# A change to a kernel

A Trainium2 kernel in raw Bass. Each change is traced through the code before it is run; then its result is given, and at the end why.

## The inputs

From the reference program:

~~~python
D_MODEL = 1024
BATCH = 1
SEQ = 1024
DEPTH = 1
DEC_BATCH = 8
DEC_SEQ = 4
PAST_LEN = 2048
PAGE_SIZE = 128
HEAD_DIM = 64
ATTN_HEADS = D_MODEL // HEAD_DIM
KV_HEADS = ATTN_HEADS // 4
GQA_GROUP = ATTN_HEADS // KV_HEADS
WINDOW = 128
N_BUCKETS = 32
MAX_DISTANCE = 128
RET_HEADS = 4
RET_DV = D_MODEL // RET_HEADS
RET_DK = RET_DV // 2
RET_CHUNK = 128
ROPE_BASE = 10000.0
IN_WIDTH = (ATTN_HEADS + 2 * KV_HEADS) * HEAD_DIM + RET_HEADS * (2 * RET_DK + 2 * RET_DV) + 2 * D_MODEL
N_GROUPS = 4
EXPERTS_PER_GROUP = 8
N_EXPERTS = N_GROUPS * EXPERTS_PER_GROUP
TOP_K = 2
EXPERT_FF = D_MODEL // 2
MOE_BLOCK = 128
NORM_EPS = 1e-6
NEG_INF = -1e30
kernel_name = 'hybrid_swa_sink_retention_hmoe_step'
_drawn_inputs = setup_inputs
def setup_inputs(seed: int = 0) -> dict:
    key = jax.random.key(seed)
    ks = jax.random.split(key, 24)
    def nrm(k, shape, scale):
        return jax.random.normal(k, shape, jnp.float32) * scale
    attn_w = ATTN_HEADS * HEAD_DIM
    ret_w = RET_HEADS * RET_DV
    return {
        'x_prompt': nrm(ks[0], (BATCH, SEQ, D_MODEL), 1.0),
        'x_sample': nrm(ks[1], (DEC_BATCH, DEC_SEQ, D_MODEL), 1.0),
        'cache_k': nrm(ks[2], (DEPTH, DEC_BATCH, WINDOW, KV_HEADS, HEAD_DIM), 1.0),
        'cache_v': nrm(ks[3], (DEPTH, DEC_BATCH, WINDOW, KV_HEADS, HEAD_DIM), 1.0),
        'state_ret': nrm(ks[4], (DEPTH, DEC_BATCH, RET_HEADS, RET_DK, RET_DV), 0.3),
        'norm_mix': 1.0 + nrm(ks[5], (DEPTH, D_MODEL), 0.02),
        'w_in': nrm(ks[6], (DEPTH, D_MODEL, IN_WIDTH), D_MODEL ** -0.5),
        'attn_sink': nrm(ks[7], (DEPTH, ATTN_HEADS), 0.5),
        'rel_bias': nrm(ks[8], (N_BUCKETS, ATTN_HEADS), 0.5),
        'w_branch_attn': nrm(ks[9], (DEPTH, attn_w, D_MODEL), attn_w ** -0.5),
        'w_branch_ret': nrm(ks[10], (DEPTH, ret_w, D_MODEL), ret_w ** -0.5),
        'w_out': nrm(ks[11], (DEPTH, D_MODEL, D_MODEL), D_MODEL ** -0.5),
        'norm_ffn': 1.0 + nrm(ks[12], (DEPTH, D_MODEL), 0.02),
        'w_router_group': nrm(ks[13], (DEPTH, D_MODEL, N_GROUPS), D_MODEL ** -0.5),
        'b_router_group': nrm(ks[14], (DEPTH, N_GROUPS), 0.01),
        'w_router_expert': nrm(ks[15], (DEPTH, D_MODEL, N_EXPERTS), D_MODEL ** -0.5),
        'b_router_expert': nrm(ks[16], (DEPTH, N_EXPERTS), 0.01),
        'w_gate': nrm(ks[17], (DEPTH, N_EXPERTS, D_MODEL, EXPERT_FF), D_MODEL ** -0.5),
        'w_up': nrm(ks[18], (DEPTH, N_EXPERTS, D_MODEL, EXPERT_FF), D_MODEL ** -0.5),
        'w_down': nrm(ks[19], (DEPTH, N_EXPERTS, EXPERT_FF, D_MODEL), EXPERT_FF ** -0.5),
        'norm_final': 1.0 + nrm(ks[20], (D_MODEL,), 0.02),
    }
def setup_inputs(seed=0):
    import zlib
    import numpy as np
    out = dict(_drawn_inputs(seed))
    spreads = {}
    factors = {'attn_sink': 8.0, 'b_router_expert': 4.257, 'norm_final': 2.948}
    for name, (base, spread) in spreads.items():
        noise = np.random.default_rng([zlib.crc32(name.encode()), seed]).standard_normal(out[name].shape)
        drawn = base * np.exp(spread * noise) if base else spread * noise
        out[name] = __import__('jax').numpy.asarray(drawn.astype(out[name].dtype))
    for name, factor in factors.items():
        out[name] = (out[name] * factor).astype(out[name].dtype)
    return out
~~~

## The kernel

This version passes the check below. Parts that the changes do not touch are left out, as marked.

~~~python
import math
from collections import namedtuple
from contextlib import ExitStack
import numpy as np
import concourse.bass as bass
from concourse import mybir
F32 = mybir.dt.float32
F32R = mybir.dt.float32r
I32 = mybir.dt.int32
U32 = mybir.dt.uint32
ACT = mybir.ActivationFunctionType
ALU = mybir.AluOpType
AX = mybir.AxisListType.X
ds = bass.ds
P = 128
D = 1024
KT = D // P
SEQ = 1024
NB = SEQ // P
DB, DL = 8, 4
NS = DB * DL
T = SEQ + NS
NT = NB + 1
TG = T // 3
HD = 64
KVH, GQA = 4, 4
HEADS = KVH * GQA
WINDOW = 128
BUCKETS = 32
SKEW = 3 * P
# ... lines 31 to 36 left out
C_QR, C_KR, C_VR, C_GR, C_GA, C_GRT = 1536, 2048, 2560, 3584, 4608, 5632
NG, EPG = 4, 8
# ... lines 39 to 119 left out
def t_layout_product(pe, banks, w, x, ready=None):
    for k in range(KT):
        if ready:
            ready(k)
        for n, (a, b) in enumerate(((0, 0), (0, 1), (1, 0))):
            for g in range(3):
                mm = pe.matmul(banks[g][:, 0:TG], w[a][:, k, :], x[b][:, k, g * TG:(g + 1) * TG],
                               start=(k == 0 and n == 0), stop=(k == KT - 1 and n == 2))
    return mm
# ... lines 129 to 135 stand in the diff
        sp.dma_start(ch.raw[:, slot], src).then_inc(ch.w_sems[stage][slot], 16)
class BiasTables:
    def __init__(self, ch, sb):
        self.relb = sb("n_relb", [BUCKETS, HEADS])
        self.hot = sb("n_skewhot", [BUCKETS, SKEW])
        self.mask = sb("n_skewmask", [HEADS, SKEW])
        self.shot = sb("n_samphot", [BUCKETS, DL, P + NS])
        self.smask = sb("n_sampmask", [P, P + NS])
        self.sinkhot = sb("n_sinkhot", [HEADS, KVH, P])
        self.sinkcol = sb("n_sinkcol", [HEADS, 1])
# ... lines 146 to 148 left out
def stage_front(nc, ch):
# ... lines 150 to 152 left out
    turned, hi_done, lo_done, ident_in = sem("n_turned"), sem("n_hi"), sem("n_lo"), sem("n_ident")
    w_in, w_hi, w_lo, kv_mm, k_out, v_out, zeroed = (
# ... lines 155 to 157 left out
    q_hi, q_lo, q_mm, q_out = sem("nq_hi"), sem("nq_lo"), sem("nq_mm"), sem("nq_out")
    kd_done, kt_turned, kt_done = sem("nk_kd"), sem("nk_turned"), sem("nk_out")
    XB = 3
    with ExitStack() as st:
        sb = ch.sbuf(st)
# ... lines 163 to 168 left out
        raw = lambda q: pieces(ch.raw[:, q] if q < 3 else raw3)
# ... lines 170 to 175 left out
        wH, wL = sb("kv_wH", [P, KT, 4 * P], F32R), sb("kv_wL", [P, KT, 4 * P], F32R)
# ... lines 177 to 182 left out
                def load(t):
                    m, s = rows_of(t), t % XB
                    if t >= XB:
                        sp.wait_ge(scale_done, t - XB + 1)
                    sp.dma_start(xb[0:m, s, :], ch.x_sample if t == NB else ch.x_prompt[t * P:(t + 1) * P, :]).then_inc(x_in[s], 16)
# ... lines 188 to 424 left out
def stage_attention(nc, ch):
    sem = ch.sem
    w_in, stored = ch.w_sems["attention"], sem("a_stored")
    bias_in, ck_in, cv_in = [ch.bias0_in, sem("a_bias1")], sem("a_ck"), sem("a_cv")
    kd_done, vd_done, kt_turned, kt_done = sem("a_kd"), sem("a_vd"), sem("a_ktt"), sem("a_kt")
    hi_done, lo_done, q_mm, q_out = sem("a_hi"), sem("a_lo"), sem("a_qmm"), sem("a_qout")
    s_mm, s_sum, m_red, nm_done, d_done = sem("a_smm"), sem("a_ssum"), sem("a_mred"), sem("a_nm"), sem("a_d")
    p_exp, sink_exp, den_done, rcp_done, p_norm = sem("a_pexp"), sem("a_sexp"), sem("a_den"), sem("a_rcp"), sem("a_pnorm")
    p_turned, pt_hi, pt_lo, o_mm, o_out = sem("a_pt"), sem("a_pth"), sem("a_ptl"), sem("a_omm"), sem("a_oout")
# ... lines 434 to 437 left out
    CK = 4
    QG = T // CK
# ... lines 440 to 442 left out
    NBLK = KVH * NB
    READY = {0: 5, 2: 6, 4: 7, 6: 8}
    projected = lambda c, k: 2 * CK * c + k
    with ExitStack() as st:
        sb = ch.sbuf(st)
        raw = ch.raw
# ... lines 449 to 467 stand in the diff
            return S2[m // NB == KVH - 1] if m % 3 == 2 else S01[:, m % 3]
        def s_bank(g):
            return banks[g % 2][:, (g // 2) * 2 * P:(g // 2 + 1) * 2 * P]
        q_bank = lambda k: banks[2 + k % 2]
        def cols_of(m):
            return slice(P, 2 * P) if m % NB == 0 else slice(0, 2 * P)
        with nc.Block() as block:
# ... lines 475 to 482 stand in the diff
                    for a in range(P // COPIES):
                        sp.dma_start(bias[c % 2][a * COPIES:(a + 1) * COPIES], ch.skew_read[a][:, c * GQA:(c + 1) * GQA, :]).then_inc(bias_in[c % 2], 16)
                def cached_keys(c):
                    sp.wait_ge(z_mm, c * Z_PER)
                    for b in range(DB):
                        for o in range(2):
                            sp.dma_start(cKV[:, b, o, :], ch.cache_k[b, :, c * HD:(c + 1) * HD]).then_inc(ck_in, 16)
                def cached_values(c):
                    sp.wait_ge(z_mm, c * Z_PER + 3)
                    for b in range(DB):
                        for o in range(2):
                            sp.dma_start(cKV[:, b, o, :], ch.cache_v[b, :, c * HD:(c + 1) * HD]).then_inc(cv_in, 16)
                cached_keys(0)
                biases(1)
                sp.dma_start(ch.new_k_prompt, ch.K[:, NB - 1, :]).then_inc(stored, 16)
# ... lines 498 to 504 stand in the diff
                        for b in range(DB):
                            sp.dma_start(ch.new_k_sample[b, WINDOW - DL:WINDOW, :], ch.K[b * DL:(b + 1) * DL, NB, :]).then_inc(stored, 16)
                            sp.dma_start(ch.new_v_sample[b, WINDOW - DL:WINDOW, :], ch.V[b * DL:(b + 1) * DL, NB, :]).then_inc(stored, 16)
                    if c + 1 < KVH:
# ... lines 509 to 516 stand in the diff
            @block.gpsimd
            def _(pool):
                def keys(c, q):
# ... lines 520 to 523 left out
                    tiles = slice(q * 4, min(q * 4 + 4, NT))
                    n = tiles.stop - tiles.start
                    pool.tensor_copy(Kd[:, 0:n], ch.K[:, tiles, c * HD:(c + 1) * HD].rearrange("p n (o d) -> p n o d", o=1)
                                     .broadcast_to([P, n, 2, HD])).then_inc(kd_done, 1)
                def values(c):
                    if c:
                        pool.wait_ge(z_mm, c * Z_PER)
                    pool.tensor_copy(Vd[:], ch.V[0:NS, NB, c * HD:(c + 1) * HD].rearrange("p (o d) -> p o d", o=1)
                                     .broadcast_to([NS, 2, HD])).then_inc(vd_done, 1)
# ... lines 533 to 551 left out
            def _(act):
                def split_hi(c, f):
                    act.wait_ge(w_in[f], c * 16 + 16)
                    if c >= 2:
                        act.wait_ge(q_mm, projected(c - 2, (f + 1) * CK))
                    act.activation(wH[:, f], raw[:, f], ACT.Copy).then_inc(hi_done, 1)
# ... lines 558 to 564 stand in the diff
                    act.activation(out[:, c * 2:c * 2 + 2, n * P:(n + 1) * P],
                                   banks[6][:, 0:2 * P].rearrange("p (f i) -> p f i", f=2), ACT.Copy).then_inc(o_out, 1)
                def exps(m):
                    S, s, w = scores_of(m), m % 3, cols_of(m)
                    act.wait_ge(nm_done, m + 1)
                    for g in range(GQA):
                        ins = act.activation(S[:, g, w], S[:, g, w], ACT.Exp, bias=nm[:, s, g:g + 1], accum_out=rs[:, s, g:g + 1])
                    ins.then_inc(p_exp, 1)
                    act.wait_ge(d_done, m + 1)
                    act.activation(es[:, s, :], dd[:, s, :], ACT.Exp).then_inc(sink_exp, 1)
                def turned_copy(m):
                    act.wait_ge(p_turned, 2 * m + 1)
                    act.activation(PT[:, 0], banks[4][:].rearrange("p (g i) -> p g i", g=GQA), ACT.Copy).then_inc(pt_hi, 1)
                def sampled(c, step):
# ... lines 579 to 581 left out
                    if step == 3:
                        act.activation(ZT[:, 0, :], b7[:, 0:P], ACT.Copy)
                        act.activation(ZT[0:NS, 1, :], b7[0:NS, P:2 * P], ACT.Copy).then_inc(z_out, 1)
                def sampled_exp(c):
                    act.wait_ge(z_nm, c + 1)
                    act.activation(Z[:], Z[:], ACT.Exp, bias=zs[:, 0:1], accum_out=zs[:, 1:2]).then_inc(z_exp, 1)
                    act.wait_ge(z_d, c + 1)
                    act.activation(zs[:, 3:4], zs[:, 2:3], ACT.Exp).then_inc(z_sexp, 1)
                split_hi(1, 0)
                exps(0)
                for c in range(KVH):
                    for n in range(NB):
                        m = c * NB + n
                        if m + 1 < NBLK:
                            exps(m + 1)
# ... lines 597 to 609 stand in the diff
            def _(dve):
                def split_lo(c, f):
                    dve.wait_ge(hi_done, (c - 1) * 2 + f + 1)
                    dve.tensor_tensor(wL[:, f], raw[:, f], wH[:, f].bitcast(F32), ALU.subtract).then_inc(lo_done, 1)
                def keys(c, q):
                    dve.wait_ge(kt_turned, (c - 1) * 3 + q + 1)
                    w = 4 * P if q < 2 else NS
                    dve.tensor_copy(kT[:, q * 4 * P:q * 4 * P + w], b7[:, 0:w]).then_inc(kt_done, 1)
                def biased(m):
# ... lines 619 to 622 left out
                    if m >= 3:
                        dve.wait_ge(p_turned, 2 * (m - 2))
# ... lines 625 to 693 left out
                for c in range(KVH):
                    for n in range(NB):
# ... lines 696 to 703 left out
                        if m + 2 < NBLK:
# ... lines 705 to 708 left out
                            sampled_scores(c)
                        if n == 3:
# ... lines 711 to 719 stand in the diff
                def turn_keys(c, q):
                    pe.wait_ge(kd_done, (c - 1) * 3 + q + 1)
# ... lines 722 to 724 left out
                    for t in tiles:
                        at = t - q * 4
                        tr = pe.transpose(b7[:, at * P:(at + 1) * P], Kd[:, at].rearrange("p o d -> p (o d)"), ch.ident[:])
                    tr.then_inc(kt_turned, 1)
                def scores(m):
                    c, b = divmod(m, NB)
                    if m:
                        pe.wait_ge(s_sum, m)
# ... lines 733 to 741 left out
                def weigh(m):
                    c, n = divmod(m, NB)
                    pe.wait_ge(pt_hi, m + 1)
                    pe.wait_ge(pt_lo, m + 1)
                    pe.wait_ge(o_out, m)
                    for kb in range(0 if n else 1, 2):
                        for par in range(2):
                            mm = pe.matmul(banks[6][par * HD:(par + 1) * HD, 0:2 * P], ch.V[:, n - 1 + kb, c * HD:(c + 1) * HD],
                                           PT[:, kb, 2 * par:2 * par + 2].rearrange("p f i -> p (f i)"), start=(kb == (0 if n else 1)), stop=(kb == 1))
                    mm.then_inc(o_mm, 1)
                def chunk(c, k):
                    f, g = divmod(k, CK)
                    if projected(c, k) >= 2:
                        pe.wait_ge(q_out, projected(c, k) - 1)
                    pe.wait_ge(lo_done, c * 2 + f + 1)
                    for kk in range(KT):
                        cols = slice(g * QG, (g + 1) * QG)
                        mm = split_matmuls(pe, q_bank(k)[:, 0:QG], (wH[:, f, kk, :], wL[:, f, kk, :]), (ch.xH[:, kk, cols], ch.xL[:, kk, cols]),
                                           kk == 0, kk == KT - 1)
                    mm.then_inc(q_mm, 1)
                def turn(m):
                    pe.wait_ge(p_norm, m + 1)
                    for kb in range(2):
                        pe.wait_ge(pt_hi if kb == 0 else pt_lo, m)
                        for g in range(GQA):
                            src = kb if m % NB else 1
# ... lines 768 to 803 left out
                for c in range(KVH):
                    for n in range(NB):
                        m = c * NB + n
                        if m + 2 < NBLK:
                            scores(m + 2)
                        turn(m)
# ... lines 810 to 817 stand in the diff
                        if n in Z_AT:
                            sampled(c, Z_AT[n])
                        weigh(m)
# ... lines 821 to 824 left out
        self.ch, self.h, self.kmask, self.vcopy, self.v, self.rot, self.S0, self.skdec, self.scdec = ch, h, kmask, vcopy, v, rot, S0, skdec, scdec
# ... lines 826 to 852 left out
def branch_programs(nc, ch):
    sem = ch.sem
    KINDS = 3
    w_in = ch.w_sems["branch"]
    hi_done, lo_done, mm_done = sem("b_hi"), sem("b_lo"), sem("b_mm")
    a_hi, a_lo = sem("b_ahi"), sem("b_alo")
    ga_out, gr_out, m1_out, gr_st, m1_st = sem("b_ga"), sem("b_gr"), sem("b_m1"), sem("b_grst"), ch.m1_st
    ch.b_mm, ch.b_gr, ch.b_m1, ch.b_gr_st = mm_done, gr_out, m1_out, gr_st
    with ExitStack() as st:
        sb = ch.sbuf(st)
        assert nc.sbuf_base == ch.attn_at
        ch.g_H, ch.g_L = (nc.alloc_sbuf_tensor_at(n, [P, 2, KT, P], F32R, offset=at) for n, at in (("r_gH", ch.m1_at - 16 * D), ("r_gL", ch.m1_at - 8 * D)))
        brL, brH = sb("brL", [P, KT, T], F32R), sb("brH", [P, KT, T], F32R)
        raw = ch.raw
        wH, wL = sb("b_wH", [P, KINDS, KT, P], F32R), sb("b_wL", [P, KINDS, KT, P], F32R)
        ga, gr = sb("b_ga_s", [P, T]), sb("b_gr_s", [P, T])
        m1 = nc.alloc_sbuf_tensor_at("b_m1_s", [P, T], F32, offset=ch.m1_at)
        assert nc.sbuf_base <= ch.m1_at - 16 * D
        banks = ch.banks
# ... lines 872 to 879 stand in the diff
            step(KT - 1, 1, True)
        def sync(sp):
# ... lines 882 to 921 stand in the diff
            for i in range(2):
# ... lines 923 to 937 stand in the diff
                    split_lo(m + 1, 1)
                else:
# ... lines 940 to 964 stand in the diff
    sem = ch.sem
    ORDER = [(C_GR, DV, 4), (C_GR + P, DV, 5), (C_QR, DK, 0), (C_KR, DK, 1), (C_VR, DV, 2), (C_VR + P, DV, 3)]
    PIECES = len(ORDER)
# ... lines 968 to 970 left out
    before = lambda h, k=0: DVT + len(CHUNKS) * h + k
    w_in = ch.w_sems["retention"]
    tab_in, hi_done, lo_done, g_mm, sg_done, g_done = sem("r_tab"), ch.r_hi, ch.r_lo, sem("r_gmm"), sem("r_sg"), sem("r_g")
# ... lines 974 to 981 left out
    with ExitStack() as st:
        sb = ch.sbuf(st)
        raw = ch.raw
        wH, wL = sb("r_wH", [P, KT, PIECES * P], F32R), sb("r_wL", [P, KT, PIECES * P], F32R)
# ... lines 986 to 997 left out
        ch.states_at = nc.sbuf_base
        S = sb("r_S", [P, DV])
# ... lines 1000 to 1011 left out
        ch.r_done, ch.s0_new, ch.p_mm, ch.r_ready = r_done, s0_new, p_mm, (v_out, rot_a, t_out)
        late = ch.late = Late(ch, RH - 1, kmask, vcopy, v, rot, S0, skdec, scdec, km_done, z_mm, s0_in, s0_new)
        def lane(b):
            return slice(b % len(LANES) * NS, (b % len(LANES) + 1) * NS)
# ... lines 1016 to 1018 left out
        def walk(eng, body):
            with eng.Fori(0, RH - 1) as h:
# ... lines 1021 to 1027 stand in the diff
                              (sqdec, "samp_q_decay"), (cdec, "c_decay"), (scdec, "samp_c_decay"), (skdec, "samp_k_decay"), (ones, "ones")):
                sp.dma_start(dst[:], ch.c[name]).then_inc(tab_in, 16)
            def load(h, p):
                c0, step, _ = ORDER[p % PIECES]
                sp.wait_ge(lo_done, h * PIECES + p - 1)
                apart(sp, ch)
                sp.dma_start(raw[:, p % 2], ch.w_in[:, :, ds((h + p // PIECES) * step + c0, P)]).then_inc(w_in[p % 2], 16)
# ... lines 1035 to 1039 left out
            sp.wait_ge(lo_done, RH * PIECES)
            first_loads(sp, ch, "merge")
        def gpsimd(pool):
# ... lines 1043 to 1048 left out
            def head(h, last):
# ... lines 1050 to 1057 left out
                for t in range(NT):
# ... lines 1059 to 1062 left out
                    dst = r.rearrange("p (a b) (s d) -> p a b s d", b=2, s=2)[:, :, 0]
# ... lines 1064 to 1098 left out
        def scalar(act):
            def split_hi(h, p, count):
                slot = ORDER[p][2]
                act.wait_ge(w_in[p % 2], count)
                act.activation(wH[:, :, slot * P:(slot + 1) * P], raw[:, p % 2], ACT.Copy).then_inc(hi_done, 1)
            def sigmoid(bank, f, g):
                return act.activation(gs[:, f, g * TG:(g + 1) * TG], bank[:, 0:TG], ACT.Sigmoid)
            def body(h, last):
# ... lines 1107 to 1133 left out
                for t in range(NT):
# ... lines 1135 to 1154 left out
                    if t == NB and not last:
# ... lines 1156 to 1158 left out
                            next_piece(k)
                        next_piece(len(CHUNKS) - 1)
# ... lines 1161 to 1167 stand in the diff
                act.wait_ge(g_mm, f + 1)
                for g in range(3):
                    ins = sigmoid(banks[3 * f + g], f, g)
                ins.then_inc(sg_done, 1)
            walk(act, body)
        def vector(dve):
            def split_lo(h, p):
                slot = ORDER[p][2]
                cols = slice(slot * P, (slot + 1) * P)
                dve.wait_ge(hi_done, h * PIECES + p + 1)
                dve.tensor_tensor(wL[:, :, cols], raw[:, p % 2], wH[:, :, cols].bitcast(F32), ALU.subtract).then_inc(lo_done, 1)
            def silu(bank, f, g):
                cols = slice(g * TG, (g + 1) * TG)
# ... lines 1181 to 1392 left out
        self.ch, self.w_in = ch, ch.w_sems["out"]
# ... lines 1394 to 1400 left out
    def load(self, sp, j):
        f = j // self.HALF
        sp.dma_start(self.raw(j), self.ch.w_out[:, self.tiles(j), f * 512:(f + 1) * 512]).then_inc(self.w_in[j], 16)
    def hi(self, act, j):
        act.wait_ge(self.w_in[j], 16)
        return act.activation(self.H[j // self.HALF][:, self.tiles(j)], self.raw(j), ACT.Copy)
    def lo(self, dve, j):
        high = self.H[j // self.HALF][:, self.tiles(j)]
        return dve.tensor_tensor(self.L[j // self.HALF][:, self.tiles(j)], self.raw(j), high.bitcast(F32), ALU.subtract)
def merge_programs(nc, ch, ret):
    sem = ch.sem
    w_in, hi_done, lo_done, mm_done = ch.w_sems["merge"], sem("m_hi"), sem("m_lo"), sem("m_mm")
# ... lines 1413 to 1417 left out
        sb = ch.sbuf(st)
        assert nc.sbuf_base == ch.ret_at
        rL, rH = sb("m_rL", [P, KT, T], F32R), sb("m_rH", [P, KT, T], F32R)
        raw = ch.raw
        wH, wL = sb("m_wH", [P, 2, KT, P], F32R), sb("m_wL", [P, 2, KT, P], F32R)
        gate, m1 = sb("m_gate", [P, 2, T]), sb("m_m1", [P, T])
# ... lines 1424 to 1444 left out
        ch.merge_early = Early(early_scalar, early_vector)
# ... lines 1446 to 1511 left out
            def split_lo(s, count):
                dve.wait_ge(hi_done, count)
                dve.tensor_tensor(wL[:, s], raw[:, s], wH[:, s].bitcast(F32), ALU.subtract).then_inc(lo_done, 1)
# ... lines 1515 to 1568 left out
    hi_done, lo_done, mm_done, x_in = sem("o_hi"), sem("o_lo"), sem("o_mm"), [sem("o_x0"), sem("o_x1")]
# ... lines 1570 to 1581 left out
        sb = Room(nc, weights_at, ch.tables_at)
# ... lines 1583 to 1591 left out
        iota, groups, before, ones = over("t_iota", [P, P]), over("t_groups", [P, NE]), over("t_before", [P, P]), over("t_ones", [P, P])
        lg, fine = over("t_lg", [P, NL]), over("t_fine", [P, NE])
        gm8, fm8, gi8, fi8 = over("t_gm8", [P, 8]), over("t_fm8", [P, 8]), over("t_gi8", [P, 8], U32), over("t_fi8", [P, 8], U32)
        gidx, less, eg, den = over("t_gidx", [P, 1]), over("t_less", [P, 2]), over("t_eg", [P, NG]), over("t_den", [P, 4])
        hot, both, cum = over("t_hot", [P, NT, 2, NE]), over("t_both", [P, 2, NE]), over("t_cum", [P, NT, NE])
        eid, rank, slotp, slotf = over("t_eid", [P, NT, 2]), over("t_rank", [P, NT, 2]), over("t_slotp", [P, 2, NE]), over("t_slotf", [P, 2])
        slots = over("t_slots", [P, NT, 2], I32)
# ... lines 1599 to 1628 left out
            def store(t):
                m, s = rows_of(t), t % 2
                pool.wait_ge(add_done, t + 1)
                pool.dma_start(ch.x2_d[t * P:t * P + m, :], x2[0:m, s]).then_inc(x2_st[s], 16)
                pool.wait_ge(xn_done, t + 1)
                pool.dma_start(ch.xn2_d[t * P:t * P + m, :], xn[0:m, s]).then_inc(xn_st[s], 16)
# ... lines 1635 to 1677 left out
            def split_hi(kind, qs):
                for q in qs:
                    act.wait_ge(ch.e_w_in[kind][q], 16)
                    act.activation(ch.e_H[kind][:, q], ch.e_raw[kind][:, q], ACT.Copy).then_inc(ch.e_w_hi[kind], 1)
# ... lines 1682 to 1704 left out
            def done(ins):
                ins.then_inc(step, 1)
                count[0] += 1
                dve.wait_ge(step, count[0])
# ... lines 1709 to 1791 left out
            def split_lo(kind, q):
                dve.wait_ge(ch.e_w_hi[kind], q + 1)
                dve.tensor_tensor(ch.e_L[kind][:, q], ch.e_raw[kind][:, q], ch.e_H[kind][:, q].bitcast(F32), ALU.subtract).then_inc(ch.e_w_lo[kind], 1)
# ... lines 1795 to 1936 left out
def expert_chunk(sp, ch, kind, e, q, into=None):
    w = {"g": ch.w_gate, "u": ch.w_up, "d": ch.w_down}[kind][ds(e, 1)]
    dst = ch.e_raw[into or kind][:, q]
    if kind == "d":
        src = w.rearrange("o (k p) n -> p (o k) n", p=P)[:, q, :]
    else:
        src = w.rearrange("o (p k) n -> p (o k n)", p=P)[:, q * 1024:(q + 1) * 1024]
    sp.dma_start(dst, src).then_inc(ch.e_w_in[into or kind][q], 16)
class Room:
    def __init__(self, nc, at, end):
        self.nc, self.at, self.end = nc, at, end
    def __call__(self, name, shape, dt=F32):
        tensor = self.nc.alloc_sbuf_tensor_at(name, shape, dt, offset=self.at)
        self.at += -(-4 * math.prod(shape[1:]) // 32) * 32
        assert self.at <= self.end
        return tensor
class Beyond:
    def __init__(self, ch, sb, apart_sb, served):
        self.ch, self.served = ch, served
# ... lines 1956 to 1967 left out
        ch = self.ch
# ... lines 1969 to 1979 left out
        ch, idx, rows = self.ch, self.idx, self.rows
# ... lines 1981 to 2025 left out
        ch, banks, rows, xT, h, hT = self.ch, self.ch.banks, self.rows, self.xT, self.h, self.hT
# ... lines 2027 to 2050 left out
class Combine:
    ORDER = (8, 0, 1, 2, 3, 4, 5, 6, 7)
# ... lines 2053 to 2056 left out
        self.ch, self.gain, self.served = ch, gain, served
# ... lines 2058 to 2069 left out
        ch = self.ch
# ... lines 2071 to 2115 left out
        def weigh(t):
            i = self.ON_DVE.index(t)
            dve.wait_ge(self.y_in[t], 16)
            dve.scalar_tensor_tensor(out=Y[:, t, 0], in0=Y[:, t, 0], scalar=gates[:, t, 0:1], in1=x2[:, t], op0=ALU.mult, op1=ALU.add).then_inc(self.half, 1)
            dve.wait_ge(self.half, i + 1)
            dve.scalar_tensor_tensor(out=Y[:, t, 1], in0=Y[:, t, 1], scalar=gates[:, t, 1:2], in1=Y[:, t, 0], op0=ALU.mult, op1=ALU.add).then_inc(self.a_done, 1)
# ... lines 2122 to 2177 left out
    w_in = ch.e_w_in
# ... lines 2179 to 2184 left out
        sb = ch.sbuf(st)
        raw, H, L = ch.e_raw, ch.e_H, ch.e_L
        idx, rows = ch.e_idx, ch.e_rows
        xH, xL = sb("e_xH", [P, KT, P], F32R), sb("e_xL", [P, KT, P], F32R)
# ... lines 2189 to 2211 left out
                def load(kind, e):
                    for q in range(NQ):
                        sp.wait_ge(w_lo[kind], (e - 1) * NQ + q + 1)
                        expert_chunk(sp, ch, kind, e, q)
# ... lines 2216 to 2267 left out
                def split_hi(kind, e):
                    for q in range(NQ):
                        act.wait_ge(w_in[kind][q], e * 16 + 16)
                        act.wait_ge(used[kind], e * NQ + q + 1)
                        act.activation(H[kind][:, q], raw[kind][:, q], ACT.Copy).then_inc(w_hi[kind], 1)
# ... lines 2273 to 2311 left out
                def split_lo(kind, e):
                    for q in range(NQ):
                        dve.wait_ge(w_hi[kind], e * NQ + q + 1)
                        dve.tensor_tensor(L[kind][:, q], raw[kind][:, q], H[kind][:, q].bitcast(F32), ALU.subtract).then_inc(w_lo[kind], 1)
# ... lines 2316 to 2425 left out
def hybrid_decoder_layer(nc, ins, outs, consts):
    ch = Chip()
    ch.c = consts
    k_tiles = lambda w: w.rearrange("o (k p) n -> p (o k) n", p=P)
    ch.x_prompt = ins["x_prompt"].rearrange("b t d -> (b t) d")
    ch.x_sample = ins["x_sample"].rearrange("b t d -> (b t) d")
    ch.cache_k, ch.cache_v = (ins[n].rearrange("o b w h d -> (o b) w (h d)") for n in ("cache_k", "cache_v"))
    ch.state_ret = ins["state_ret"].rearrange("o b h d e -> (o b) h d e")
    ch.norm_mix, ch.norm_ffn = ins["norm_mix"], ins["norm_ffn"]
    ch.norm_final = ins["norm_final"].rearrange("(o d) -> o d", o=1)
    ch.w_in, ch.w_attn, ch.w_ret, ch.w_out = (k_tiles(ins[n]) for n in ("w_in", "w_branch_attn", "w_branch_ret", "w_out"))
    ch.w_rg, ch.w_re = (ins[n].rearrange("o (p k) n -> p (o k) n", p=P) for n in ("w_router_group", "w_router_expert"))
    ch.b_rg, ch.b_re = ins["b_router_group"], ins["b_router_expert"]
    ch.attn_sink, ch.attn_sink_row = ins["attn_sink"].rearrange("o h -> h o"), ins["attn_sink"]
    ch.rel_bias = ins["rel_bias"]
    ch.w_gate, ch.w_up, ch.w_down = (ins[n].rearrange("o e a b -> (o e) a b") for n in ("w_gate", "w_up", "w_down"))
    ch.y_prompt = outs["y_prompt"].rearrange("b t d -> (b t) d")
    ch.y_sample = outs["y_sample"].rearrange("b t d -> (b t) d")
    ch.new_k_prompt, ch.new_v_prompt = (outs[n].rearrange("o b w h d -> (o b w) (h d)") for n in ("new_k_prompt", "new_v_prompt"))
    ch.new_k_sample, ch.new_v_sample = (outs[n].rearrange("o b w h d -> (o b) w (h d)") for n in ("new_k_sample", "new_v_sample"))
    ch.new_state_prompt = outs["new_state_prompt"].rearrange("o b h d e -> (o b h) d e")
    ch.new_state_sample = outs["new_state_sample"].rearrange("o b h d e -> (o b) h d e")
    skew = nc.dram_tensor("skew", [HEADS, COPIES * SKEW], F32).ap()
    ch.skew = skew
    ch.skew_read = [bass.AP(skew.tensor, P - 1 - a * COPIES, [[SKEW - 1, COPIES], [COPIES * SKEW, HEADS], [1, 2 * P]]) for a in range(P // COPIES)]
    ch.gate_t = nc.dram_tensor("gate_t", [P, KT, T], F32).ap()
    ch.m1_t = nc.dram_tensor("m1_t", [P, KT, T], F32).ap()
    ch.x2_d = nc.dram_tensor("x2_d", [T, D], F32).ap()
    ch.xn2_d = nc.dram_tensor("xn2_d", [T, D], F32).ap()
    ch.toktab = nc.dram_tensor("toktab", [SLOTS, 2], I32).ap()
    ch.y_d = nc.dram_tensor("y_d", [2 * T, D], F32).ap()
    with ExitStack() as top:
        ch.sbuf = lambda st: (lambda name, shape, dt=F32: st.enter_context(nc.sbuf_tensor(name, shape, dt)))
        sb = ch.sbuf(top)
        ch.passed = nc.alloc_semaphore(name="passed")
# ... lines 2461 to 2464 left out
        ch.sem = mixer_sem
        ch.banks = [top.enter_context(nc.psum_tensor(f"bank{i}", [P, 512], F32)) for i in range(8)]
        ch.ident = sb("identity", [P, P])
        ch.tokens, ch.slots2, ch.gates = sb("tokens", [P, NT, 2, 2], I32), sb("slots2", [P, NT, 2], I32), sb("gates", [P, NT, 2])
# ... lines 2469 to 2474 stand in the diff
        ch.tables_at = x2_at
        ch.experts_at = -(-nc.sbuf_base // 32) * 32
        with ExitStack() as xs:
            sb = ch.sbuf(xs)
            ch.xH, ch.xL = sb("xH", [P, KT, T], F32R), sb("xL", [P, KT, T], F32R)
            ch.raw = sb("raw", [P, 3, KT, P])
            ch.w_sems = {stage: [ch.sem(f"w_{stage}{slot}") for slot in range(3 if stage in ("kv", "branch") else 2)]
                         for stage in ("kv", "attention", "branch", "retention", "merge")}
            ch.r_hi, ch.r_lo = ch.sem("r_hi"), ch.sem("r_lo")
            ch.m1_st, ch.s_stored, ch.s0_stored = ch.sem("b_m1st"), ch.sem("r_stored"), ch.sem("r_s0s")
            ch.bias0_in = ch.sem("a_bias0")
            ch.bias_out, ch.cache_out = ch.sem("n_bout"), ch.sem("n_cout")
            ch.w_sems["out"] = [nc.alloc_semaphore(name=f"w_out{slot}") for slot in range(KT)]
# ... lines 2488 to 2496 stand in the diff
                    ch.sinkrow, ch.sink_in = sb("a_sinkrow", [P, HEADS]), ch.sem("a_sink")
                    with ExitStack() as bt:
# ... lines 2499 to 2502 left out
            with ExitStack() as rs:
# ... lines 2504 to 2543 left out
        ch.x2_tiles, ch.x2_in = nc.alloc_sbuf_tensor_at("x2_tiles", [P, NT, D], F32, offset=x2_at), ch.sem("c_x")
# ... lines 2545 to 2552 left out
    arrays, ins, outs, consts = {}, {}, {}, {}
# ... lines 2554 to 2556 left out
        ins[name] = nc.dram_tensor(f"in_{name}", a.shape, mybir.dt.from_np(a.dtype), kind="ExternalInput").ap()
# ... lines 2558 to 2566 left out
~~~

## The check

Each version is built for the chip and then run in the instruction-level simulator with its race detector on. The run must end, and the outputs must be finite and agree with the reference within bounds. A version can fail by a data race, a semaphore race, a deadlock, NaN or inf, wrong values, a read of memory that it has not written, or a refusal by the build. The simulator fills memory that was never written with NaN and refuses most reads of bytes that still belong to an earlier tile. The race detector takes semaphore waits and drains, with what follows from them, as order. Queue order serves between TensorE's matmuls and transposes, except in the row-tile case below; on another engine it does not order a compute instruction's write after an earlier compute instruction's read, whatever the distance. It also counts as data races, when nothing orders them, two engines on one PSUM bank and 32-partition quadrant, reads included; two matmuls from different row tiles of one tiling mode into one bank and quadrant; and two Pool instructions in which different Q7 cores both read or both write the same 16 partitions, the cores being counted from each operand's start partition. A wait on an engine's compute instruction covers its earlier compute instructions. Most reads of SBUF or PSUM bytes last written under another tensor's name are refused, padding included.

## Change 1, to the kernel above

~~~diff
--- before.py
+++ after.py
@@ -129,7 +129,7 @@
 def first_loads(sp, ch, stage):
     sources = {"kv": [ch.w_in[:, :, C_K + q * P:C_K + (q + 1) * P] for q in range(3)],
                "attention": (ch.w_in[:, :, 0:P], ch.w_in[:, :, P:2 * P]),
-               "branch": (ch.w_in[:, :, C_GA:C_GA + P], ch.w_in[:, :, C_GRT:C_GRT + P], ch.w_attn[:, :, 0:P]),
+               "branch": (ch.w_in[:, :, C_GA:C_GA + P], ch.w_in[:, :, C_GA + P:C_GA + 2 * P], ch.w_attn[:, :, 0:P]),
                "retention": (ch.w_in[:, :, C_GR:C_GR + P], ch.w_in[:, :, C_GR + P:C_GR + 2 * P]),
                "merge": (ch.w_ret[:, :, 0:P], ch.w_ret[:, :, P:2 * P])}[stage]
     for slot, src in enumerate(sources):
@@ -449,19 +449,22 @@
         over_wH = nc.alloc_sbuf_tensor_at("a_S_last", [P, GQA, 2 * P], F32, offset=nc.sbuf_base)
         wH, wL = sb("a_wH", [P, 2, KT, P], F32R), sb("a_wL", [P, 2, KT, P], F32R)
         out, qT, kT, Kd = ch.attn, ch.qT, ch.kT, ch.Kd
+        early = Room(nc, ch.skew_rows_at, ch.skew_rows_at + 4 * SKEW)
         Vd = sb("a_Vd", [NS, 2, HD])
         bias = [raw[:, 2].rearrange("p k n -> p (k n)").rearrange("p (g n) -> p g n", g=GQA), sb("a_bias_t", [P, GQA, 2 * P])[:]]
         S01 = sb("a_S", [P, 2, GQA, 2 * P])
         S2 = [out[:, 6:8, :].rearrange("p k t -> p (k t)")[:, 0:GQA * 2 * P].rearrange("p (g n) -> p g n", g=GQA), over_wH[:]]
         PT = sb("a_PT", [P, 2, GQA, P])
-        negsink = sb("a_negsink", [P, HEADS])
-        nm, dd, es, rs, rcp, ninv = (sb("a_" + n, [P, 3, GQA]) for n in ("nm", "dd", "es", "rs", "rcp", "den"))
+        negsink = early("a_negsink", [P, HEADS])
+        nm, dd, es, rs = (early("a_" + n, [P, 3, GQA]) for n in ("nm", "dd", "es", "rs"))
+        rcp, ninv = (sb("a_" + n, [P, 3, GQA]) for n in ("rcp", "den"))
         cKV = sb("a_cKV", [P, DB, 2, HD])
         cKT = cKV[:].rearrange("p b o d -> p b (o d)")
-        zq, zall = sb("a_zq", [P, DB * (P + 16)]), sb("a_zall", [P, P])
+        zq, zall = sb("a_zq", [P, DB * (P + 16)]), early("a_zall", [P, P])
         ZT = sb("a_ZT", [P, 2, P])
-        Z = sb("a_Z", [P, P + NS])
+        Z = early("a_Z", [P, P + NS])
         zs = sb("a_zs", [P, 6])
+        assert nc.sbuf_base <= ch.gates_r_at
         banks = ch.banks
         b7 = banks[7]
         def scores_of(m):
@@ -475,8 +478,9 @@
             @block.sync
             def _(sp):
                 def weights(c, f):
+                    at = (c * 256 if c < KVH else C_GRT) + f * P
                     sp.wait_ge(lo_done, (c - 2) * 2 + f + 1)
-                    sp.dma_start(raw[:, f], ch.w_in[:, :, c * 256 + f * P:c * 256 + (f + 1) * P]).then_inc(w_in[f], 16)
+                    sp.dma_start(raw[:, f], ch.w_in[:, :, at:at + P]).then_inc(w_in[f], 16)
                 def biases(c):
                     if c >= 2:
                         sp.wait_ge(s_sum, (c - 1) * NB)
@@ -498,7 +502,7 @@
                 sp.dma_start(ch.new_v_prompt, ch.V[:, NB - 1, :]).then_inc(stored, 16)
                 for c in range(KVH):
                     cached_values(c)
-                    if c + 2 < KVH:
+                    if c + 2 <= KVH:
                         weights(c + 2, 0)
                         weights(c + 2, 1)
                     if c == 0:
@@ -509,8 +513,8 @@
                         cached_keys(c + 1)
                     if c + 2 < KVH:
                         biases(c + 2)
-                sp.wait_ge(lo_done, 2 * (KVH - 1))
-                sp.wait_ge(s_sum, NBLK)
+                sp.wait_ge(lo_done, 2 * KVH)
+                sp.wait_ge(s_sum, (KVH - 1) * NB)
                 first_loads(sp, ch, "branch")
                 sp.wait_ge(stored, 16 * (2 + 2 * DB))
                 sp.wait_ge(ch.cache_out, 16 * 2)
@@ -558,7 +562,11 @@
                 def queries(c, k):
                     act.wait_ge(q_mm, projected(c, k) + 1)
                     f, g = divmod(k, CK)
-                    act.activation(qT[:, (c + 1) % 2, f, g * QG:(g + 1) * QG], q_bank(k)[:, 0:QG], ACT.Copy, scale=HD ** -0.5).then_inc(q_out, 1)
+                    cols = slice(g * QG, (g + 1) * QG)
+                    if c + 1 < KVH:
+                        act.activation(qT[:, (c + 1) % 2, f, cols], q_bank(k)[:, 0:QG], ACT.Copy, scale=HD ** -0.5).then_inc(q_out, 1)
+                    else:
+                        act.activation(ch.gates_r[:, f, cols], q_bank(k)[:, 0:QG], ACT.Copy).then_inc(q_out, 1)
                 def out_evac(m):
                     c, n = divmod(m, NB)
                     act.wait_ge(o_mm, m + 1)
@@ -597,13 +605,12 @@
                         turned_copy(m)
                         if n == 3:
                             sampled_exp(c)
-                        if c + 1 < KVH:
-                            queries(c, n)
+                        queries(c, n)
                         if Z_AT.get(n) in (0, 1, 3):
                             sampled(c, Z_AT[n])
-                        if n == 0 and c + 1 < KVH:
+                        if n == 0:
                             split_hi(c + 1, 1)
-                        if n == 4 and c + 2 < KVH:
+                        if n == 4 and c + 1 < KVH:
                             split_hi(c + 2, 0)
                         out_evac(m)
             @block.vector
@@ -711,9 +718,9 @@
                             sampled_norm(c)
                         if n == 5:
                             sampled_out(c)
-                        if n == 0 and c + 1 < KVH:
+                        if n == 0:
                             split_lo(c + 1, 1)
-                        if n == 4 and c + 2 < KVH:
+                        if n == 4 and c + 1 < KVH:
                             split_lo(c + 2, 0)
             @block.tensor
             def _(pe):
@@ -810,8 +817,7 @@
                         if n == 5 and c + 1 < KVH:
                             pe.wait_ge(z_out, c * Z_OUT + 3)
                             turn_keys(c + 1, 0)
-                        if c + 1 < KVH:
-                            chunk(c, n)
+                        chunk(c, n)
                         if n in (6, 7) and c + 1 < KVH:
                             pe.wait_ge(z_done, c + 1)
                             turn_keys(c + 1, n - 5)
@@ -872,8 +878,10 @@
         def bank_set(m2, q):
             b = 3 * ((m2 * KINDS + q) % 2)
             return banks[b:b + 3]
+        done = lambda m, q: m * KINDS + q - 1
+        FIRST = ((1, 0), (2, 1), (0, 2), (1, 2))
         def walk(eng, step):
-            with eng.Fori(0, KT // 2 - 1) as j:
+            with eng.Fori(1, KT // 2 - 1) as j:
                 for m2 in range(2):
                     step(j * 2 + m2, m2, False)
             step(KT - 2, 0, False)
@@ -882,40 +890,71 @@
             def load(m, q):
                 src = (ch.w_in[:, :, ds(m * P + C_GA, P)], ch.w_in[:, :, ds(m * P + C_GRT, P)], ch.w_attn[:, :, ds(m * P, P)])[q]
                 sp.dma_start(raw[:, q], src).then_inc(w_in[q], 16)
-            with sp.Fori(1, KT) as m:
+            sp.wait_ge(lo_done, 1)
+            load(2, 0)
+            sp.wait_ge(lo_done, 2)
+            load(2, 1)
+            sp.wait_ge(lo_done, 3)
+            load(1, 2)
+            sp.wait_ge(lo_done, 4)
+            load(2, 2)
+            with sp.Fori(3, KT) as m:
                 for q in range(KINDS):
-                    sp.wait_ge(lo_done, m * KINDS - KINDS + q + 1)
+                    sp.wait_ge(lo_done, m * KINDS + q - KINDS - 1)
                     apart(sp, ch)
                     load(m, q)
-            sp.wait_ge(lo_done, KT * KINDS)
+            sp.wait_ge(lo_done, done(KT, 0) - 1)
             first_loads(sp, ch, "retention")
         def gpsimd(pool):
-            with pool.Fori(0, KT) as m:
+            def store(t, m, src, sem_done):
+                pool.dma_start(t[:, ds(m, 1), :].rearrange("p o t -> p (o t)"), src).then_inc(sem_done, 16)
+            for f in range(2):
+                pool.wait_ge(gr_out, f + 1)
+                store(ch.gate_t, f, ch.gates_r[:, f], gr_st)
+            for m in range(2):
+                pool.wait_ge(m1_out, m + 1)
+                store(ch.m1_t, m, m1[:], m1_st)
+            with pool.Fori(2, KT) as m:
                 pool.wait_ge(gr_out, m + 1)
                 apart(pool, ch)
-                pool.dma_start(ch.gate_t[:, ds(m, 1), :].rearrange("p o t -> p (o t)"), gr[:]).then_inc(gr_st, 16)
+                store(ch.gate_t, m, gr[:], gr_st)
                 pool.wait_ge(m1_out, m + 1)
                 apart(pool, ch)
-                pool.dma_start(ch.m1_t[:, ds(m, 1), :].rearrange("p o t -> p (o t)"), m1[:]).then_inc(m1_st, 16)
+                store(ch.m1_t, m, m1[:], m1_st)
         def scalar(act):
+            def hi(slot, q, loads):
+                act.wait_ge(w_in[q], loads * 16)
+                act.activation(wH[:, slot], raw[:, q], ACT.Copy).then_inc(hi_done, 1)
             def split_hi(m, q):
-                act.wait_ge(w_in[q], m * 16 + 16)
-                act.activation(wH[:, q], raw[:, q], ACT.Copy).then_inc(hi_done, 1)
-            split_hi(0, 0)
-            split_hi(0, 1)
+                hi(q, q, m + (1 if q == 2 else 0))
+            def sigmoid(dst, banks3, done_sem):
+                for g in range(3):
+                    ins = act.activation(dst[:, g * TG:(g + 1) * TG], banks3[g][:, 0:TG], ACT.Sigmoid)
+                ins.then_inc(done_sem, 1)
+            hi(1, 0, 1)
+            hi(2, 1, 1)
             for k in range(KT):
                 act.activation(brH[:, k, :], ch.attn[:, k, :], ACT.Copy).then_inc(a_hi, 1)
-            split_hi(0, 2)
+            hi(0, 2, 1)
+            for f in range(2):
+                act.activation(ch.gates_r[:, f], ch.gates_r[:, f], ACT.Sigmoid).then_inc(gr_out, 1)
+            act.wait_ge(mm_done, 1)
+            sigmoid(ga, bank_set(0, 0), ga_out)
+            hi(1, 2, 2)
+            act.wait_ge(mm_done, 2)
+            sigmoid(gr, bank_set(0, 1), ga_out)
+            act.wait_ge(mm_done, 3)
+            split_hi(2, 0)
+            act.wait_ge(mm_done, 4)
+            split_hi(2, 1)
+            split_hi(2, 2)
             def step(m, m2, last):
                 act.wait_ge(m1_out, m)
                 act.wait_ge(gr_st, m * 16)
                 for q in range(2 if last else KINDS):
-                    act.wait_ge(mm_done, m * KINDS + q + 1)
+                    act.wait_ge(mm_done, m * KINDS + q - 1)
                     if q < 2:
-                        dst, done = ((ga, ga_out), (gr, gr_out))[q]
-                        for g in range(3):
-                            ins = act.activation(dst[:, g * TG:(g + 1) * TG], bank_set(m2, q)[g][:, 0:TG], ACT.Sigmoid)
-                        ins.then_inc(done, 1)
+                        sigmoid((ga, gr)[q], bank_set(m2, q), (ga_out, gr_out)[q])
                     if not last:
                         split_hi(m + 1, q)
             walk(act, step)
@@ -923,15 +962,34 @@
                 act.wait_ge(ch.w_sems["retention"][i], 16)
                 act.activation(ch.g_H[:, i], raw[:, i], ACT.Copy).then_inc(ch.r_hi, 1)
         def vector(dve):
+            def lo(slot, q, count):
+                dve.wait_ge(hi_done, count)
+                dve.tensor_tensor(wL[:, slot], raw[:, q], wH[:, slot].bitcast(F32), ALU.subtract).then_inc(lo_done, 1)
             def split_lo(m, q):
-                dve.wait_ge(hi_done, m * KINDS + q + 1)
-                dve.tensor_tensor(wL[:, q], raw[:, q], wH[:, q].bitcast(F32), ALU.subtract).then_inc(lo_done, 1)
-            split_lo(0, 0)
-            split_lo(0, 1)
+                lo(q, q, m * KINDS + q - 1)
+            def weigh(banks3, gate):
+                for g in range(3):
+                    cols = slice(g * TG, (g + 1) * TG)
+                    ins = dve.tensor_tensor(m1[:, cols], banks3[g][:, 0:TG], gate[:, cols], ALU.mult)
+                ins.then_inc(m1_out, 1)
+            lo(1, 0, 1)
+            lo(2, 1, 2)
             for k in range(KT):
                 dve.wait_ge(a_hi, k + 1)
                 dve.tensor_tensor(brL[:, k, :], ch.attn[:, k, :], brH[:, k, :].bitcast(F32), ALU.subtract).then_inc(a_lo, 1)
-            split_lo(0, 2)
+            lo(0, 2, 3)
+            lo(1, 2, 4)
+            dve.wait_ge(mm_done, 3)
+            dve.wait_ge(ga_out, 1)
+            dve.wait_ge(gr_st, 32)
+            weigh(bank_set(0, 0), ga)
+            split_lo(2, 0)
+            dve.wait_ge(mm_done, 4)
+            dve.wait_ge(ga_out, 2)
+            dve.wait_ge(m1_st, 16)
+            weigh(bank_set(0, 1), gr)
+            split_lo(2, 1)
+            split_lo(2, 2)
             def step(m, m2, last):
                 if not last:
                     split_lo(m + 1, 0)
@@ -940,25 +998,27 @@
                     for i in range(2):
                         dve.wait_ge(ch.r_hi, i + 1)
                         dve.tensor_tensor(ch.g_L[:, i], raw[:, i], ch.g_H[:, i].bitcast(F32), ALU.subtract).then_inc(ch.r_lo, 1)
-                dve.wait_ge(mm_done, m * KINDS + 3)
+                dve.wait_ge(mm_done, m * KINDS + 1)
                 dve.wait_ge(ga_out, m + 1)
                 dve.wait_ge(m1_st, m * 16)
-                for g in range(3):
-                    cols = slice(g * TG, (g + 1) * TG)
-                    ins = dve.tensor_tensor(m1[:, cols], bank_set(m2, 2)[g][:, 0:TG], ga[:, cols], ALU.mult)
-                ins.then_inc(m1_out, 1)
+                weigh(bank_set(m2, 2), ga)
                 if not last:
                     split_lo(m + 1, 2)
             walk(dve, step)
         def tensor(pe):
-            with pe.Fori(0, KT // 2) as j:
+            for i, (slot, q) in enumerate(FIRST):
+                pe.wait_ge(lo_done, i + 1)
+                if i >= 2:
+                    pe.wait_ge(ga_out, i - 1)
+                    pe.wait_ge(a_lo, KT)
+                t_layout_product(pe, bank_set(0, i), (wH[:, slot], wL[:, slot]), (ch.xH, ch.xL) if q < 2 else (brH, brL)).then_inc(mm_done, 1)
+            pe.wait_ge(m1_out, 1)
+            with pe.Fori(1, KT // 2) as j:
                 for m2 in range(2):
                     m = j * 2 + m2
                     for q, free in ((0, (gr_out, m)), (1, (m1_out, m)), (2, (ga_out, m + 1))):
-                        pe.wait_ge(lo_done, m * KINDS + q + 1)
+                        pe.wait_ge(lo_done, m * KINDS + q - 1)
                         pe.wait_ge(*free)
-                        if q == 2:
-                            pe.wait_ge(a_lo, KT)
                         t_layout_product(pe, bank_set(m2, q), (wH[:, q], wL[:, q]), (ch.xH, ch.xL) if q < 2 else (brH, brL)).then_inc(mm_done, 1)
         return Programs(sync, gpsimd, scalar, vector, tensor)
 def retention_programs(nc, ch, ret):
@@ -1021,7 +1081,7 @@
                 body(h, False)
             body(RH - 1, True)
         def sync(sp):
-            sp.wait_ge(ch.b_mm, 3 * KT)
+            sp.wait_ge(ch.b_mm, 3 * KT - 2)
             sp.wait_ge(ch.b_m1, KT)
             sp.wait_ge(ch.b_gr_st, 16 * KT)
             for dst, name in ((cos, "cos"), (sin, "sin"), (decay, "decay"), (sdecay, "samp_decay"), (qdec, "q_decay"), (kdec, "k_decay"),
@@ -1161,7 +1221,7 @@
                         gate_chunk(len(CHUNKS) - 1)
                     if t == NB:
                         root(t)
-            act.wait_ge(ch.b_mm, 3 * KT)
+            act.wait_ge(ch.b_mm, 3 * KT - 2)
             for p in range(2, PIECES):
                 split_hi(0, p, 16 * (p // 2 + 1))
             for f in range(DVT):
@@ -2469,6 +2529,7 @@
         ch.beyond = sb("beyond", [1, 1 + MAXOVER], I32)
         rows_at = nc.sbuf_top - 4 * D
         ch.m1_at = nc.sbuf_top - 4 * T
+        ch.gates_r_at = nc.sbuf_top - 2 * 4 * T
         ch.idx_at = rows_at - 4 * 2 * IDX
         ch.out_at = (nc.sbuf_top - 2 * 4 * KT * 512) // 32 * 32
         x2_at = ch.idx_at - 4 * NT * D
@@ -2488,9 +2549,11 @@
             with ExitStack() as ab:
                 ch.attn_at = nc.sbuf_base
                 ch.attn = ch.sbuf(ab)("attn", [P, KT, T])
+                ch.gates_r = nc.alloc_sbuf_tensor_at("gates_r", [P, 2, T], F32, offset=ch.gates_r_at)
                 with ExitStack() as at:
                     sb = ch.sbuf(at)
                     ch.sampbias, ch.negsink_rows = sb("sampbias", [P, KVH, P + NS]), sb("negsink_rows", [P, KVH])
+                    ch.skew_rows_at = -(-nc.sbuf_base // 32) * 32
                     ch.skew_rows = sb("n_skew", [HEADS, SKEW])
                     ch.K, ch.V = sb("K", [P, NT, KVH * HD]), sb("V", [P, NT, KVH * HD])
                     ch.qT, ch.kT, ch.Kd = sb("a_qT", [P, 2, 2, T]), sb("a_kT", [P, T]), sb("a_Kd", [P, 5, 2, HD])
~~~

### Trace

1. The hunks, in order.
 - `first_loads`: branch slot 1 becomes columns `C_GA + P`, which is tile 1 of the q=0 kind.
 - Attention buffers: `negsink`, `nm`, `dd`, `es`, `rs`, `zall` and `Z` move into Room `early` over `skew_rows`. An assert against `gates_r_at` is added.
 - Attention sync: `weights` gains c=4 from `C_GRT`, and the final waits become `lo_done` 8 and `s_sum` 24.
 - Attention scalar, vector and tensor: a fourth pass of `queries`, `split_hi`, `split_lo` and `chunk` at c=3. Its result goes to `gates_r`.
 - Branch: four products peeled (`FIRST`), counts lowered by 2, stores from `gates_r`, helpers `hi`, `lo`, `sigmoid`, `weigh`.
 - Retention: `ch.b_mm` waits become `3 * KT - 2`.
 - Top level: `gates_r_at`, `gates_r`, `skew_rows_at`.

2. Does `early` fit? The Room has 4*384 = 1536 bytes. It takes negsink 64, four of 48 rounded to 64 (256), zall 512 and Z 4*160 = 640. The sum is 1472, so the Room's assert holds. Since `skew_rows_at` is rounded up, the Room could pass the end of `n_skew` only by less than 32 bytes, and 64 are spare.

3. Are the old readers of `n_skew` finished? The tensor goes to the DRAM `skew`, and the biases are read back from there. The lines that store it and wait on `bias_out`, and the first write of `negsink`, are left out. Nothing printed shows an error there.

4. Weight counts for c=4. Loads on `w_in[f]` are c=0 (`first_loads`), c=1 (front stage, unprinted), then 2, 3 and 4. `split_hi(4, f)` waits for 80 = 5*16, which agrees. `weights(4, f)` waits `lo_done` 5+f, which is the lo of c=3, so `raw[:, f]` is free.

5. Order of the hi splits: (1,0), (1,1), (2,0), (2,1), (3,0), (3,1), (4,0) at c=2 n=4, (4,1) at c=3 n=0. `split_hi(4,0)` waits `q_mm` 20, which is `chunk(2,3)`, the last reader of the c=3 weights in `wH[:, 0]`. `split_hi(4,1)` waits 24. `split_lo` waits `hi_done` 7 and 8. `chunk(3,k)` waits `lo_done` 7 for k=0..3 and 8 for k=4..7. The counts are consistent.

6. `raw[:, 2]` as branch slot 2: `bias[0]` is `raw[:, 2]`, used for c=0 and c=2; c=3 uses `a_bias_t`. Blocks 16..23 are through at `s_sum` 24, so the lowered wait is enough.

7. What else lives in `wH` during c=3? `over_wH = nc.alloc_sbuf_tensor_at("a_S_last", [P, GQA, 2 * P], F32, offset=nc.sbuf_base)` stands directly before `wH, wL = sb("a_wH", [P, 2, KT, P], F32R), ...`. `a_S_last` takes 4*256*4 = 4096 bytes per partition. `wH[:, 0]` takes 8*128*4 = 4096 bytes from the same base. They are exactly the same bytes.

8. When is `a_S_last` used? `scores_of(m)` returns `S2[m // NB == KVH - 1]` when m % 3 == 2. In c=3 (m = 24..31) that is m=26 and m=29. Earlier such blocks use `out[:, 6:8]`, which c=3 must fill with its own output. Before the change the last reader of `wH[:, 0]` was `chunk(2,3)`, at m=19, so the overlay was free. The change leaves it in place.

9. Who reads `wH[:, 0]` now? `chunk(3,k)` with f = k // 4 = 0 runs at n=0..3, m=24..27, through `wH[:, f, kk, :]`. The DVE loop works two blocks ahead (`if m + 2 < NBLK`), in step with PE's `scores(m + 2)`, so the biased scores of m=26 should be written around m=24. Even if that body is placed differently, `exps(26)` is issued on ACT at m=25 and writes `S[:, g, w]` into the same bytes, and `turn(26)` needs it before `chunk(3,2)`.

10. Is there a line that orders the write after `chunk(3,0..3)`? `biased(26)` shows `p_turned` 2*(26-2) = 48, which is met by `turn(23)`. `s_mm` for block 26 comes from `scores(26)`, issued on PE before `turn(24)` and `chunk(3,0)`. Neither covers `chunk(3,0)`. A `q_mm` wait would be needed; the printed ones sit in `split_hi` and `queries`, on ACT. Lines 619-622 and 625 onward are partly left out, but they are unchanged from a kernel where no c=3 chunk existed.

11. Could some wait cover all four chunks by accident? No: `turn(26)` consumes block 26's probabilities, and PE issues it before `chunk(3,2)` and `chunk(3,3)`. So those two always read after the scores overwrote slot 0. `chunk(3,0)` on PE, 24 split products after `turn(24)`, stands beside the DVE write with nothing between them. The engines have their own instruction streams and synchronize only through semaphores, as the Trainium skill's architecture page says, so this is a data race. The later chunks would also read bytes last written under `a_S_last`, or wrong weights, but later in the run.

12. Branch banks and slots. `FIRST` uses wH slots 1, 2, 0, 1 and bank bases 0, 3, 0, 3. Product 2 waits `ga_out` 1 and product 3 waits `ga_out` 2. `hi(1, 2, 2)` waits `mm_done` 1 before reusing slot 1. Slot 0 is refilled after `mm_done` 3, slot 1 after 4, slot 2 after at least 2. At m=2, q=0 waits `lo_done` 5 and `m1_out` 1; q=1 waits 6 and `m1_out` 2. All close.

13. Branch totals: 4 + 6*3 = 22 products, and 3*8-2 = 22. `lo_done` ends at 22 = `done(8,0)-1`. `w_in[2]` reaches 48 for (2,2), as `m + 1` asks. Kind 0's second load gives 32 for m=2.

14. `m1` overlays `gates_r[:, 1]`. Its first `weigh` waits `gr_st` 32, so both gate stores have landed. `g_L` overlays `gates_r[:, 0]`, but is written at the end, after the same stores. These close.

15. Space: `assert nc.sbuf_base <= ch.gates_r_at` guards the new tensor. The total cannot be formed from the printed lines. The moves into `early` shrink the sequential allocation by 1472 bytes or so.

16. Weighing: the branch rewrite and the counts hold. The fault is the overlay of `a_S_last` on `wH[:, 0]`, made live in c=3 by the fourth projection. The unordered pair of DVE score write and PE read by `chunk(3,0)` should be met first, as a data race. A refusal of the read under another name is the next most likely report.

Verdict before the run: it fails with a data race (chance of passing: 4 in 100).

### Result

The version failed with a data race.

~~~text
RaceCondition: Single-core race (core 0)
WRITE(a_S_last_949) without proper synchronization with prior op READ(a_wH) which is PE instruction #1548, but this WRITE is only synchronized with PE instructions through #1539.
Prior Instruction I-3791 :  PE Matmult wait:S[a_lo]>=7 out=[dt.float32@bank2_set:[[512, 128], [1, 264]]] in=[dt.float32r@xH_set:[[8448, 128], [1, 264]], dt.float32r@a_wH_set:[[2048, 128], [1, 128]]] start_tensor_calc=True stop_tensor_calc=False tile_size=(128, 128) tile_position=(0, 0) 
Current Instruction I-2273 : DVE TensorTensor wait:S[a_pt]>=48 out=[dt.float32@a_S_last_949_set:[[1024, 128], [1, 512]]] in=[dt.float32@bank0_set:[[512, 128], [1, 512]], dt.float32@a_bias_t_set:[[1024, 128], [512, 2], [1, 256]]] op=AluOpType.add 
~~~

## Trying a fix

Steps 7 to 10 found it: the write to `a_S_last_949` is block 26's biased score, waiting `a_pt` 48; the unordered `a_wH` read is PE #1548, past the covered #1539. Block 26 needs another home: `bias[0]`, idle after block 23, until `turn(29)`.

~~~diff
--- before.py
+++ after.py
@@ -447,5 +447,4 @@
         sb = ch.sbuf(st)
         raw = ch.raw
-        over_wH = nc.alloc_sbuf_tensor_at("a_S_last", [P, GQA, 2 * P], F32, offset=nc.sbuf_base)
         wH, wL = sb("a_wH", [P, 2, KT, P], F32R), sb("a_wL", [P, 2, KT, P], F32R)
         out, qT, kT, Kd = ch.attn, ch.qT, ch.kT, ch.Kd
@@ -454,5 +453,5 @@
         bias = [raw[:, 2].rearrange("p k n -> p (k n)").rearrange("p (g n) -> p g n", g=GQA), sb("a_bias_t", [P, GQA, 2 * P])[:]]
         S01 = sb("a_S", [P, 2, GQA, 2 * P])
-        S2 = [out[:, 6:8, :].rearrange("p k t -> p (k t)")[:, 0:GQA * 2 * P].rearrange("p (g n) -> p g n", g=GQA), over_wH[:]]
+        S2 = [out[:, 6:8, :].rearrange("p k t -> p (k t)")[:, 0:GQA * 2 * P].rearrange("p (g n) -> p g n", g=GQA), bias[0]]
         PT = sb("a_PT", [P, 2, GQA, P])
         negsink = early("a_negsink", [P, HEADS])
@@ -515,5 +514,5 @@
                         biases(c + 2)
                 sp.wait_ge(lo_done, 2 * KVH)
-                sp.wait_ge(s_sum, (KVH - 1) * NB)
+                sp.wait_ge(p_turned, 2 * (NBLK - 2))
                 first_loads(sp, ch, "branch")
                 sp.wait_ge(stored, 16 * (2 + 2 * DB))
~~~

`raw[:, 2]` has the same 4096 bytes and shape. The `p_turned` 48 wait of block 26 follows block 23's last bias read through `p_norm`, and `p_turned` 60 ends `turn(29)` before branch slot 2 is loaded. No space is added. The risks are an unprinted user of `over_wH` or `bias[0]`, and a branch or retention fault hidden so far, such as an unprinted count of `b_mm`; the printed branch counts close. Chance of passing: 82 in 100.

The patched version passed the check.

The run confirms that this race is gone and that no other shows in the simulator; the patched version was not run on a chip. The patch cures the fault and keeps the fourth projection. It gives up loading branch slots 0 and 1 before `turn(29)`, which only slot 2 needs; splitting `first_loads` would avoid that. The forecast's link through `p_norm` leaned on left-out lines, and the run reported nothing against it.

## Why change 1 failed

The deciding rule is that engines are ordered only through semaphores (the Trainium skill's architecture page). Before the change, the last PE reader of `wH[:, 0]` was `chunk(2,3)`, issued before `turn(23)`, so the DVE's `p_turned` wait covered it. A chip would be harmed: `turn(26)` precedes `chunk(3,2)` on PE, so chunks 2 and 3 multiply by overwritten weights on any schedule (not run).

The trace in hindsight. Steps 7 to 11 decided it. Step 9's placement of the DVE write and step 10's "Neither covers" leaned on left-out lines; the message settles the second for this pair, and agrees with the first without showing where in the DVE loop the write stands. Step 10's "A `q_mm` wait would be needed" names no workable repair: a wait of block 26 for all four chunks would deadlock, because PE reaches `chunk(3,2)` only after `turn(26)`. Step 3 also rested on unseen lines. The patched version keeps `early` and the branch unchanged, so that doubt, the branch counts of steps 12 to 14 and the space of step 15 are settled for the simulator. Step 6's lowered wait was enough only while slot 2 held nothing but biases; with scores in it the load has to wait for `turn(29)`. The overwritten weights and the read under another name of step 11 have no source in the patched version, which has no `a_S_last`.

To carry over. When a change adds later reads of a buffer, as a loop's new last trip does, look for tensors that share its bytes, and check that each write that would destroy the data is ordered after the new reads, by its own wait or through a chain of waits. If that order would deadlock, give the tensor other bytes, and check the waits of those bytes' other users too.
